# A change to a kernel

A Trainium2 kernel in raw Bass. Each change is traced through the code before it is run; then its result is given, and at the end why.

## The inputs

From the reference program:

~~~python
D_MODEL = 1024
BATCH = 1
SEQ = 256
DEPTH = 2
EPS = 1e-6
ROPE_THETA = 10000.0
N_BRANCH = 3
LRU_WIDTH = 512
LRU_BLOCKS = 8
LRU_BLOCK = LRU_WIDTH // LRU_BLOCKS
LRU_CONV = 4
LRU_C = 8.0
RET_HEADS = 8
RET_DK = 64
RET_DV = 64
RET_CHUNK = 128
MLA_HEADS = 8
MLA_Q_RANK = 384
MLA_KV_RANK = 256
MLA_NOPE = 64
MLA_ROPE = 32
MLA_V = 64
ATTN_BLOCK = 128
D_FF = 2816
FFN_CONV = 3
IN_SIZES = (LRU_WIDTH, LRU_WIDTH,
            RET_HEADS * RET_DK, RET_HEADS * RET_DK, RET_HEADS * RET_DV, RET_HEADS * RET_DV,
            MLA_Q_RANK, MLA_KV_RANK, MLA_ROPE,
            N_BRANCH * D_MODEL)
N_IN = (2 * LRU_WIDTH + 2 * RET_HEADS * RET_DK + 2 * RET_HEADS * RET_DV
        + MLA_Q_RANK + MLA_KV_RANK + MLA_ROPE + N_BRANCH * D_MODEL)
kernel_name = "hybrid_lru_retention_mla_convglu"
~~~

The reference program's inputs, by name, type and shape:

~~~text
x: float32 [1, 256, 1024]
c: float32 [1, 1024]
positions: int32 [1, 256]
ada_w: float32 [2, 1024, 6144]
ada_b: float32 [2, 6144]
mix_pre_g: float32 [2, 1024]
mix_post_g: float32 [2, 1024]
w_in: float32 [2, 1024, 6816]
lru_conv_w: float32 [2, 4, 512]
lru_conv_b: float32 [2, 512]
lru_wa: float32 [2, 8, 64, 64]
lru_ba: float32 [2, 512]
lru_wx: float32 [2, 8, 64, 64]
lru_bx: float32 [2, 512]
lru_lambda: float32 [2, 512]
lru_wo: float32 [2, 512, 1024]
ret_wo: float32 [2, 512, 1024]
mla_q_norm_g: float32 [2, 384]
mla_w_uq: float32 [2, 384, 768]
mla_kv_norm_g: float32 [2, 256]
mla_w_ukv: float32 [2, 256, 1024]
mla_wo: float32 [2, 512, 1024]
w_out: float32 [2, 1024, 1024]
ffn_pre_g: float32 [2, 1024]
ffn_post_g: float32 [2, 1024]
ffn_w_up: float32 [2, 1024, 5632]
ffn_conv_w: float32 [2, 3, 5632]
ffn_conv_b: float32 [2, 5632]
ffn_w_down: float32 [2, 2816, 1024]
~~~

## The kernel

This version passes the check below. Parts that the changes do not touch are left out, as marked.

~~~python
from contextlib import ExitStack
import numpy as np
import concourse.bass as bass
from concourse import mybir
P = 128
F32 = mybir.dt.float32
F32R = mybir.dt.float32r
I32 = mybir.dt.int32
ACT = mybir.ActivationFunctionType
ALU = mybir.AluOpType
AX_X = mybir.AxisListType.X
EPS = 1e-6
ROPE_THETA = 10000.0
# ... lines 14 to 21 left out
    def at(self, l, k):
        return l * self.n + k
def constants(seq):
    f = np.arange(P)
    ident = np.eye(P)
    same_head = (f[:, None] // 64 == f[None, :] // 64).astype(np.float64)
# ... lines 28 to 42 stand in the diff
    diff = t - s
# ... lines 44 to 55 stand in the diff
     ("mla_q_norm_g", 3), ("mla_kv_norm_g", 2)],
    [("tap2", 44), ("ffn_conv_b", 44), ("lru_conv_w", 16), ("lru_conv_b", 4), ("lru_ba", 4), ("lru_bx", 4),
# ... lines 58 to 62 left out
def vectors(inputs):
    L = inputs["ada_b"].shape[0]
    packed = np.zeros((P, L, NPAR), np.float32)
    for vecs in VECTORS:
        for name, cnt in vecs:
            a = inputs["ffn_conv_w"][:, int(name[3])] if name.startswith("tap") else inputs[name]
            packed[:, :, COL[name]:COL[name] + cnt] = np.asarray(a).reshape(L, cnt, P).transpose(2, 0, 1)
    return packed
def first_rows(ada_w):
    w = np.asarray(ada_w)[0]
    d = w.shape[0]
    tiles = w[:, :d].reshape(d // P, P, d // P, P).transpose(2, 1, 0, 3).reshape(d // P, P, d)
    return np.ascontiguousarray(tiles[[0, 1, 4, 5]])
def trunk_kernel(nc, A, consts, out):
    L, N_ADA, D = A["ada_rows"].shape
    T = A["x"].shape[1]
# ... lines 79 to 95 left out
    def win(l, c0, cols):
        return A["w_in"][bass.ds(l, 1)].rearrange("a (k p) n -> p (a k) n", p=P)[:, :, c0:c0 + cols]
    def rows(name, l, k0, k1, c0, cols):
        return A[name][bass.ds(l, 1)].rearrange("a (k p) n -> p (a k) n", p=P)[:, k0:k1, c0:c0 + cols]
    mixer_blocks = []
    J = {}
    def block(name, src, k, cols):
        J[name] = len(mixer_blocks)
        mixer_blocks.append((src, k, cols))
# ... lines 105 to 147 left out
        before = [b for b in range(j) if SLOT[b] == SLOT[j]]
# ... lines 149 to 152 left out
    with ctx:
# ... lines 154 to 157 left out
        def sig(name, per_layer):
            return Sig(sem(name), per_layer)
        PS = ctx.enter_context(nc.psum_tensor("banks", [P, 8, 512], F32))
# ... lines 161 to 190 left out
        AB = sb("AB", [P, 8, T])
        CD = sb("CD", [P, 8, T])
        EF = sb("EF", [P, 8, T])
        tmp = sb("tmp", [P, 5, T])
        lat = sb("lat", [P, 5, T])
# ... lines 196 to 201 stand in the diff
        o_home = [sb(n, [P, k * T + 64], F32R) for n, k in (("oa_hi", 4), ("oa_lo", 4), ("ob_hi", 5), ("ob_lo", 5))]
        def o_views(start):
# ... lines 204 to 207 left out
        pos_i = kr[:].bitcast(I32)
        def piece(i, n=P):
            return cst[:, i:i + n]
# ... lines 211 to 218 stand in the diff
        def PC(l, name, i=0, n=1):
            return par[:, l, col[name] + i:col[name] + i + n]
# ... lines 221 to 227 left out
        tables_in = sem("tables_in")
# ... lines 229 to 245 left out
        y_ps = sig("y_ps", 6)
        p_ss, p_pt, p_sq, p_rs, p_y = sig("p_ss", 8), sig("p_pt", 4), sig("p_sq", 4), sig("p_rs", 4), sig("p_y", 8)
# ... lines 248 to 254 stand in the diff
        lx_c0, lx_c, lg_ev = sig("lx_c0", 2), sig("lx_c", 12), sig("lg_ev", 2)
        lr_ps, lr_ev = sig("lr_ps", 4), sig("lr_ev", 2)
# ... lines 257 to 262 left out
        cn, cn_hi, cn_lo = sig("cn", 1), sig("cn_hi", 1), sig("cn_lo", 1)
# ... lines 264 to 271 stand in the diff
        m_ohi, m_olo = sig("m_ohi", 2), sig("m_olo", 2)
        my_ps, mg_ps = sig("my_ps", 6), sig("mg_ps", 6)
        mg_th, mg_y, m_acc = sig("mg_th", 12), sig("mg_y", 12), sig("m_acc", 12)
# ... lines 275 to 278 left out
        def ada0_buf(t):
            def half(b, i):
                return b[:, 4 * i:4 * i + 4, :].rearrange("p a b -> p (a b)")
            return (raw[:, 1, 0:D], raw[:, 1, D:2 * D], raw[:, 2, 0:D], raw[:, 2, D:2 * D], half(EF, 0), half(EF, 1), half(AB, 0),
                    half(AB, 1), half(CD, 0), half(CD, 1), grow[:], half(h32, 1), adw[:, 0, :], adw[:, 1, :],
                    half(lat, 0), half(tmp, 0))[t]
        ON_PE = (0, 2, 8, 10)
# ... lines 286 to 307 left out
        def kv_parts(t, l, j, packed):
            v = t[:, at_slot(l, j), :].bitcast(F32) if packed == "read" else t[:, at_slot(l, j), :]
            if packed:
                v = v.rearrange("p (k two h n) -> p k two h n", k=KVK, two=2, h=HEADS)
                return [v[:, :, i] for i in range(2)]
            v = v.rearrange("p (k h two n) -> p k h two n", k=KVK, two=2, h=HEADS)
# ... lines 314 to 326 left out
        def rope_rows(h):
            r = (64 if h % 2 == 0 else 0) + 32 * (h % 4 // 2)
            return slice(r, r + 32)
# ... lines 330 to 334 left out
        def _(sp):
            sp.dma_start(ccol[:, 0, :], A["c_cols"]).then_inc(c_in, 16)
            sp.dma_start(cst[:, 0:NFIRST], consts[:, 0:NFIRST]).then_inc(cst_in, 16)
            sp.dma_start(x[:], A["x"].rearrange("o (c p) d -> p (o c) d", p=P)).then_inc(x_in, 16)
            for n in range(ADA0):
                row = D * (n % 2) + P * (n // 2)
                src = A["ada_first"][ON_PE.index(n)] if n in ON_PE else A["ada_rows"][0, row:row + P, :]
                sp.dma_start(ada0_buf(n), src).then_inc(ada0_landed(n)[0], 16)
                if n == 3:
                    sp.dma_start(par[:, 0, 2 * P:], A["vectors"][:, 0, 2 * P:]).then_inc(vec_in, 16)
# ... lines 345 to 350 stand in the diff
                        continue
                    if l > 0 or previous(j) >= 0:
                        sp.wait_ge(lo_ready.s, lo_ready.at(l, RING + previous(j) + 1))
                    if l == 0 and j in (1, 2):
                        sp.wait_ge(ada0_used, j)
                        sp.wait_ge(ada0_red, j)
                    sp.sem_inc(sp_tick, 1)
                    sp.dma_start(block_shape(raw, l, j), src(l)).then_inc(slot_in(l, j), 16)
                    if l == 0 and j == 2:
# ... lines 360 to 365 stand in the diff
                            for b in range(2):
                                blockw = A[name][bass.ds(l, 1)].rearrange("a (i b) h k -> (a b) h i k", b=2)[b]
                                sp.dma_start(wbd[64 * b:64 * b + 64, m, :, 64 * b:64 * b + 64], blockw).then_inc(wbd_in.s, 16)
                def up(l, c0, n):
                    return A["ffn_w_up"][bass.ds(l, 1)].rearrange("a (k p) n -> p (a k) n", p=P)[:, :, bass.ds(c0, n)]
                def load(j_wait, j, kind, src):
                    sp.wait_ge(lo_ready.s, lo_ready.at(l, j_wait))
                    sp.sem_inc(sp_tick, 1)
                    sp.dma_start(ffn_shape(raw, at_slot(l, j), kind), src).then_inc(slot_in(l, j), 16)
                def load_last(j, kind, src):
                    load(RING + previous(j) + 1, j, kind, src)
# ... lines 377 to 379 left out
                with sp.Fori(1, PAIRS - 2) as i:
# ... lines 381 to 391 left out
            for n in range(2 * TC):
                c, cols = n // 2, slice(512 * (n % 2), 512 * (n % 2) + 512)
                sp.wait_ge(x_ready.s, x_ready.at(L, n + 1))
                sp.dma_start(out_v[:, c, cols], x[:, c, cols]).then_inc(out_done, 16)
            sp.wait_ge(out_done, 32 * TC)
# ... lines 397 to 417 left out
        def _(act):
# ... lines 419 to 443 left out
            def split_hi(l, j, dst, src):
                act.wait_ge(*landed(l, j))
                slot_free(l, j)
                A_(dst, src, ACT.Copy).then_inc(hi_ready.s, 1)
# ... lines 448 to 472 left out
            def square(l, n, c, half):
# ... lines 474 to 479 left out
                if half == 0:
                    A_(part[:, 0, c:c + 1], sums[:, 0, c, 0:1], ACT.Identity, scale=1.0 / D, bias=eps).then_inc(n_pt.s, 1)
# ... lines 482 to 497 left out
            def post_square(l, ph, c, half):
# ... lines 499 to 506 left out
                if half == 0:
                    A_(part[:, 1, c:c + 1], sums[:, 1, c, 0:1], ACT.Identity, scale=1.0 / D, bias=eps).then_inc(p_pt.s, 1)
# ... lines 509 to 549 left out
            def flat2(t, i):
                return t[:, 2 * i:2 * i + 2, :].rearrange("p a b -> p (a b)")
# ... lines 552 to 567 left out
            for l in range(L):
                split_block(l, 3)
                if l == 0:
                    act.dma_start(cst[:, NFIRST:NCONST], consts[:, NFIRST:NCONST]).then_inc(tables_in, 16)
# ... lines 572 to 593 left out
                def gained(dst, src, name, i):
                    return A_(dst, src, ACT.Copy, scale=PC(l, name, i))
                product_done(act, l, J[("c", 0)])
# ... lines 597 to 603 stand in the diff
                gained(ob_hi[:, 2, :], PS[:, 6, 0:T], "mla_q_norm_g", 2).then_inc(cq_hi.s, 1)
                gained(lat[:, 3, :], PS[:, 6, T:2 * T], "mla_kv_norm_g", 0).then_inc(ckv_ev.s, 1)
                A_(flat2(tmp, 1), PS[:, 6, :], ACT.Square).then_inc(c_sq.s, 1)
# ... lines 607 to 609 left out
                gained(lat[:, 4, :], PS[:, 2, 0:T], "mla_kv_norm_g", 1).then_inc(ckv_ev.s, 1)
                A_(tmp[:, 4, :], PS[:, 2, 0:T], ACT.Square).then_inc(c_sq.s, 1)
# ... lines 612 to 615 left out
                for t in range(4):
                    a = A_(decays[:, t, :], h32[:, 4 + t, :], ACT.Exp, scale=PC(l, "-8sp", t))
                a.then_inc(l_at.s, 1)
                for t in range(4):
                    a = A_(h32[:, 4 + t, :], h32[:, 4 + t, :], ACT.Tanh, scale=PC(l, "8sp", t))
# ... lines 621 to 625 left out
                A_(flat2(CD, 2), PS[:, 4, :], ACT.Tanh, scale=0.5).then_inc(g_th.s, 1)
                split_block(l, 14)
                act.wait_ge(cs_ps.s, cs_ps.at(l, 1))
                A_(lat_sd[:, 0:2], PS[:, 6, 0:2], ACT.Sqrt, scale=1.0 / (QR * SCALE ** 2), bias=q_eps)
                A_(lat_sd[:, 2:4], PS[:, 6, 2:4], ACT.Sqrt, scale=1.0 / KVR, bias=eps).then_inc(cs_sd.s, 1)
                act.wait_ge(l_v.s, l_v.at(l, 1))
                A_(h32[:, 4:8, :], h32[:, 4:8, :], ACT.Sqrt, bias=tiny).then_inc(l_mult.s, 1)
                product_done(act, l, J[("g", 1)])
                A_(flat2(CD, 3), PS[:, 2, :], ACT.Tanh, scale=0.5).then_inc(g_th.s, 1)
                split_block(l, 15)
                act.wait_ge(cn.s, cn.at(l, 1))
                A_(ob_hi[:, 3:5, :], lat[:, 3:5, :], ACT.Copy).then_inc(cn_hi.s, 1)
                product_done(act, l, J[("lg", 0)])
                A_(flat2(EF, 2), PS[:, 4, :], ACT.Gelu_apprx_tanh).then_inc(lg_ev.s, 1)
                split_block(l, 16)
                def q_out(i):
                    act.wait_ge(uq_ps.s, uq_ps.at(l, i + 1))
                    A_(flat2(AB, i), PS[:, (2, 6)[i], :], ACT.Copy).then_inc(uq_ev.s, 1)
                product_done(act, l, J[("lg", 1)])
                A_(flat2(EF, 3), PS[:, 6, :], ACT.Gelu_apprx_tanh).then_inc(lg_ev.s, 1)
# ... lines 646 to 651 left out
                for i in range(2):
                    act.wait_ge(rs_av.s, rs_av.at(l, 4 * i + 4))
                    A_(flat2(lat, i), PS[:, (3, 1)[i], :], ACT.Square).then_inc(rv_sq.s, 1)
                split_block(l, 19)
                def k_out(i):
                    act.wait_ge(uk_ps.s, uk_ps.at(l, i + 1))
                    A_(flat2(CD, i), PS[:, (2, 6)[i], :], ACT.Copy).then_inc(uk_ev.s, 1)
                k_out(0)
                for i in range(2):
                    act.wait_ge(rv_ps.s, rv_ps.at(l, i + 1))
                    A_(var_sd[:, i, :], PS[:, (5, 0)[i], 0:8], ACT.Sqrt, bias=eps).then_inc(rv_sd.s, 1)
                    if i == 0:
                        k_out(1)
                for i in range(2):
                    act.wait_ge(rv_rc.s, rv_rc.at(l, i + 1))
                    A_(flat2(lat, i).rearrange("p (a b) -> p a b", b=64), var_rc[:, i, :].unsqueeze(2).to_broadcast([P, 8, 64]),
                       ACT.Copy).then_inc(rv_x.s, 1)
                split_block(l, 20)
                for c in range(TC):
# ... lines 671 to 675 left out
                    A_(flat2(CD, 2 + c), PS[:, (2, 6)[c], :], ACT.Copy).then_inc(uv_ev.s, 1)
                for i in range(2):
                    act.wait_ge(r_o.s, r_o.at(l, i + 1))
                    A_(flat2(oa_hi, i), flat2(tmp, i), ACT.Copy).then_inc(r_ohi.s, 1)
                def gate(m):
# ... lines 681 to 686 left out
                    A_(flat2(lat, m % 2), PS[:, gate_bank(m), :], ACT.Tanh, scale=0.5).then_inc(mg_th.s, 1)
# ... lines 688 to 694 left out
                def transposed(p):
# ... lines 696 to 698 left out
                    A_(ptb[:], PS[:, 3:5, 0:384], ACT.Copy).then_inc(s_tev.s, 1)
# ... lines 700 to 707 left out
                def merged_hi(i):
# ... lines 709 to 713 left out
                    A_(flat2(lb_hi if i < 2 else la_hi, i % 2), flat2(h32, i), ACT.Copy, scale=0.5).then_inc(m_hi.s, 1)
# ... lines 715 to 753 left out
                def gelu(i):
                    act.wait_ge(up_c.s, up_c.at(l, i * 2 + 1))
                    A_(flat2(EF, 0), flat2(EF, 0), ACT.Gelu_apprx_tanh).then_inc(f_gl.s, 1)
                def hidden_hi(i):
                    act.wait_ge(f_t.s, f_t.at(l, i + 1))
                    A_(hidden_tile(i)[0], flat2(tmp, 0), ACT.Copy).then_inc(f_hi.s, 1)
# ... lines 760 to 808 left out
        def _(dve):
# ... lines 810 to 832 left out
            def softplus(stage):
# ... lines 834 to 839 left out
                elif stage == 1:
                    dve.wait_ge(sp_a, 1)
                    V.tensor_scalar(spt[:, 3], spt[:, 2], 1.0, None, ALU.add).then_inc(sp_d, 1)
# ... lines 843 to 868 left out
            def split_lo(l, j, dst, whole, hi):
                dve.wait_ge(hi_ready.s, hi_ready.at(l, j + 1))
                V.tensor_tensor(dst, whole, hi, ALU.subtract).then_inc(lo_ready.s, 1)
# ... lines 872 to 900 left out
            def inverse_rms(l, n, c):
# ... lines 902 to 904 left out
                V.tensor_scalar(diag[:, c, :], ident, st[:, 4 + c:5 + c], None, ALU.mult).then_inc(n_dg.s, 1)
            def shift_scale(l, ph):
                dve.wait_ge(ada_red.s, l * (2 * NT) + NT * ph)
                V.tensor_tensor(mod[:, 0:2 * DK], mraw[:, DK:3 * DK], PC(l, "ada_b", 24 * ph, 2 * DK),
                                ALU.add).then_inc(mod_evac.s, 1)
# ... lines 910 to 924 left out
            def gate_column(l, ph):
                dve.wait_ge(ada_red.s, l * (2 * NT) + (NT * ph + DK))
                V.tensor_tensor(mod[:, 2 * DK:], mraw[:, 0:DK], PC(l, "ada_b", 24 * ph + 2 * DK, DK),
                                ALU.add).then_inc(gate_evac.s, 1)
# ... lines 929 to 937 left out
            def residual(l, ph, c):
# ... lines 939 to 942 left out
                for half in range(2):
# ... lines 944 to 946 left out
                    V.scalar_tensor_tensor(x[:, c, cols], y, st[:, 10 + c:11 + c], x[:, c, cols], ALU.mult,
                                           ALU.add).then_inc(x_ready.s, 1)
# ... lines 949 to 984 left out
            def flat2(t, i):
                return t[:, 2 * i:2 * i + 2, :].rearrange("p a b -> p (a b)")
# ... lines 987 to 994 left out
            def first_modulation(half):
                ks, bias = slice(4 * half, 4 * half + 4), PC(0, "ada_b", 0, 2 * DK)
                on_pe, on_dve = slice(4 * half, 4 * half + 2), slice(4 * half + 2, 4 * half + 4)
                dve.wait_ge(ada0_used, 2 * half + 2)
                V.tensor_tensor(mod[:, on_pe], PS[:, (7, 5)[half], 2 * P:2 * P + 2], bias[:, on_pe], ALU.add)
                dve.wait_ge(ada0_red, 6 * half + 6)
                V.tensor_tensor(mod[:, on_dve], mraw[:, on_dve], bias[:, on_dve], ALU.add)
                V.tensor_tensor(mod[:, 8 + 4 * half:12 + 4 * half], mraw[:, 8 + 4 * half:12 + 4 * half], bias[:, 8 + 4 * half:12 + 4 * half],
                                ALU.add).then_inc((mod0_evac, mod_evac.s)[half], 1)
                dve.wait_ge((mod0_evac, mod_evac.s)[half], 1)
                V.scalar_tensor_tensor(hscale[:, ks], mod[:, 8 + 4 * half:12 + 4 * half], 1.0, PC(0, "mix_pre_g", 4 * half, 4),
                                       ALU.add, ALU.mult).then_inc((mod0_ready, mod_ready.s)[half], 1)
# ... lines 1007 to 1024 left out
            def centred_values(l, c):
# ... lines 1026 to 1030 left out
                V.tensor_reduce(vsum[:, c, :], heads, AX_X, ALU.add).then_inc(v_ev.s, 1)
                dve.wait_ge(v_ev.s, v_ev.at(l, 2 * c + 1))
                V.scalar_tensor_tensor(flat2(CD, c).rearrange("p (h n) -> p h n", n=64), vsum[:, c, :].unsqueeze(2).to_broadcast([P, 8, 64]),
                                       -1.0 / 64, heads, ALU.mult, ALU.add).then_inc(v_ev.s, 1)
# ... lines 1035 to 1041 left out
            for l in range(L):
                def rope_bank(i):
                    return PS[:, (2, 4, 5, 0)[i], :].rearrange("p (a b) -> p a b", a=2)
# ... lines 1045 to 1058 stand in the diff
                    step(V.tensor_copy(rs2[:, 0], pos_i))
                    angles(sinr, cosr, inv_ret)
# ... lines 1061 to 1074 left out
                if l == 0:
                    angles(sinm, cosm, inv_mla)
                    softplus(0)
                mixer_split(l, 8)
                def ret_scores(h):
                    dve.wait_ge(rs_ps.s, rs_ps.at(l, h + 1))
                    if h >= 2:
                        dve.wait_ge(rs_av.s, rs_av.at(l, h - 1))
# ... lines 1083 to 1088 stand in the diff
                        d = 3 - tap
                        for b in range(2):
# ... lines 1091 to 1093 left out
                            V.scalar_tensor_tensor(EF[:, t, d:T], PS[:, (3, 1)[i], T * b:T * b + T - d],
                                                   PC(l, "lru_conv_w", 4 * tap + t), EF[:, t, d:T], ALU.mult,
                                                   ALU.add).then_inc(lx_c.s, 1)
                def silu(i):
                    dve.wait_ge(g_th.s, g_th.at(l, i + 1))
                    V.scalar_tensor_tensor(flat2(CD, 2 + i), flat2(CD, 2 + i), 1.0, PS[:, (4, 2)[i], :], ALU.add,
# ... lines 1100 to 1122 left out
                def rotary_key_parts():
                    product_done(dve, l, J[("c", 2)])
                    dve.wait_ge(c_sq.s, c_sq.at(l, 3))
# ... lines 1126 to 1134 stand in the diff
                dve.wait_ge(lr_ev.s, lr_ev.at(l, 2))
                V.tensor_tensor(h32[:, 0:4, :], h32[:, 0:4, :], EF[:, 0:4, :], ALU.mult).then_inc(l_ix.s, 1)
# ... lines 1137 to 1145 left out
                V.scalar_tensor_tensor(h32[:, 4:8, :], EF[:, 0:4, :], 1.0, h32[:, 4:8, :], ALU.add, ALU.mult).then_inc(l_v.s, 1)
# ... lines 1147 to 1150 left out
                V.tensor_tensor(lat[:, 3:5, :], lat[:, 3:5, :], PS[:, 6, 0:T].unsqueeze(1).to_broadcast([P, 2, T]),
# ... lines 1152 to 1158 left out
                V.tensor_tensor(ob_lo[:, 3:5, :], lat[:, 3:5, :], ob_hi[:, 3:5, :].bitcast(F32), ALU.subtract).then_inc(cn_lo.s, 1)
# ... lines 1160 to 1167 left out
                def lru_scan(t):
                    dve.wait_ge(l_u.s, l_u.at(l, 1))
                    V.tensor_tensor_scan(EF[:, t, :], decays[:, t, :], EF[:, t, :], 0.0, ALU.mult, ALU.add).then_inc(l_h.s, 1)
# ... lines 1171 to 1178 left out
                def rotary_q_parts():
                    product_done(dve, l, J[("uq", 1)])
                    dve.wait_ge(rs_av.s, rs_av.at(l, 8))
                    ps = PS[:, 4, :].rearrange("p (a b) -> p a b", a=2)
# ... lines 1183 to 1192 stand in the diff
                def group_norm(i):
                    dve.wait_ge(rv_bc.s, rv_bc.at(l, i + 1))
                    dve.wait_ge(g_ev.s, g_ev.at(l, i + 1))
                    V.tensor_tensor(flat2(tmp, i), flat2(CD, 2 + i), PS[:, (5, 0)[i], :], ALU.mult).then_inc(r_yn.s, 1)
                    dve.wait_ge(r_yn.s, r_yn.at(l, i + 1))
                    V.scalar_tensor_tensor(flat2(tmp, i), PS[:, (3, 1)[i], :], 0.5, flat2(tmp, i), ALU.mult,
                                           ALU.mult).then_inc(r_o.s, 1)
                def ret_low(i):
                    dve.wait_ge(r_ohi.s, r_ohi.at(l, i + 1))
                    V.tensor_tensor(flat2(oa_lo, i), flat2(tmp, i), flat2(oa_hi, i).bitcast(F32), ALU.subtract).then_inc(r_olo.s, 1)
# ... lines 1203 to 1212 left out
                def softmax_scores(p):
# ... lines 1214 to 1216 left out
                    V.tensor_tensor(pbuf[:], PS[:, 3:5, 0:384], mask.unsqueeze(1).to_broadcast([P, 2, 3 * P]),
                                    ALU.add).then_inc(s_m.s, 1)
# ... lines 1219 to 1226 left out
                def attended(c):
# ... lines 1228 to 1232 left out
                    V.tensor_tensor(AB[:, 4 + 2 * c:6 + 2 * c, :].rearrange("p a (h n) -> p (a h) n", n=64),
                                    PS[:, 1 + c, :].rearrange("p (h n) -> p h n", n=64),
                                    srec[:, c, :].unsqueeze(2).to_broadcast([P, HEADS, 64]), ALU.mult).then_inc(s_n.s, 1)
                def attended_low(c):
                    dve.wait_ge(m_ohi.s, m_ohi.at(l, c + 1))
                    cs = slice(P * c, P * c + P)
                    V.tensor_tensor(oa_lo[:, :, cs], PS[:, (3, 4)[c], :].rearrange("p (a b) -> p a b", a=4),
                                    oa_hi[:, :, cs].bitcast(F32), ALU.subtract).then_inc(m_olo.s, 1)
                def merge(m):
# ... lines 1242 to 1247 left out
                    dve.wait_ge(mg_th.s, mg_th.at(l, m + 1))
                    if b == 0:
                        V.scalar_tensor_tensor(flat2(h32, i), flat2(lat, m % 2), 1.0, y, ALU.add, ALU.mult).then_inc(mg_y.s, 1)
# ... lines 1251 to 1253 left out
                    t = flat2(EF, 2 + m % 2)
                    V.scalar_tensor_tensor(t, flat2(lat, m % 2), 1.0, y, ALU.add, ALU.mult).then_inc(mg_y.s, 1)
                    dve.wait_ge(mg_y.s, mg_y.at(l, m + 1))
                    V.tensor_tensor(flat2(h32, i), flat2(h32, i), t, ALU.add).then_inc(m_acc.s, 1)
                def merged_lo(i):
                    dve.wait_ge(m_hi.s, m_hi.at(l, i + 1))
                    hi, lo = (lb_hi, lb_lo) if i < 2 else (la_hi, la_lo)
                    V.scalar_tensor_tensor(flat2(lo, i % 2), flat2(h32, i), 0.5, flat2(hi, i % 2).bitcast(F32), ALU.mult,
# ... lines 1262 to 1315 left out
                def hidden(i):
                    dve.wait_ge(f_gl.s, f_gl.at(l, i + 1))
                    dve.wait_ge(up_c.s, up_c.at(l, i * 2 + 2))
                    V.tensor_tensor(flat2(tmp, 0), flat2(EF, 1), flat2(EF, 0), ALU.mult).then_inc(f_t.s, 1)
                def hidden_lo(i):
                    dve.wait_ge(f_hi.s, f_hi.at(l, i + 1))
                    hi, lo = hidden_tile(i)
                    V.tensor_tensor(lo, flat2(tmp, 0), hi.bitcast(F32), ALU.subtract).then_inc(f_lo.s, 1)
# ... lines 1324 to 1381 left out
        def _(pe):
            MM = nc.tensor.matmul
# ... lines 1384 to 1390 left out
            def flat2(t, i):
                return t[:, 2 * i:2 * i + 2, :].rearrange("p a b -> p (a b)")
# ... lines 1393 to 1400 left out
            def gate_rows(l, ph, i, bank):
                pe.wait_ge(gcol_ready.s, gcol_ready.at(l, ph + 1))
                for k in range(4):
                    g = gcol[:, 4 * i + k:4 * i + k + 1].to_broadcast([P, P])
                    ins = MM(PS[:, bank, P * k:P * k + P], g, ident, start=True, stop=True)
                ins.then_inc(grow_ps.s, 1)
            def keep_going(bank, count):
                for _ in range(count):
                    MM(PS[:, bank, 0:2 * P], ident, cst[:, 0:2 * P], start=True, stop=True)
# ... lines 1410 to 1413 left out
            def h_pair(k, cs=slice(0, T)):
# ... lines 1415 to 1426 left out
            def first_modulation(n):
# ... lines 1428 to 1430 left out
                for k in range(DK):
                    ins = MM(PS[:, (7, 5)[half], col:col + 1], ada0_buf(n)[:, P * k:P * k + P], ccol[:, 2, k:k + 1],
# ... lines 1433 to 1435 left out
            for k in range(DK):
                ins = MM(PS[:, k // 4, P * (k % 4):P * (k % 4) + P], ccol[:, 2, k:k + 1].to_broadcast([P, P]), ident, start=True,
# ... lines 1438 to 1447 left out
            for l in range(L):
                def v_product(c, i):
# ... lines 1450 to 1453 left out
                    for k in range(4):
                        kk = 4 * i + k
                        ins = mm3(PS[:, (6, 3)[c], :], (wh[:, k, :], wl[:, k, :]), h_pair(kk, slice(P * c, P * c + P)),
# ... lines 1457 to 1468 left out
                    v_product(1, 0)
# ... lines 1470 to 1489 stand in the diff
                    for b in range(2):
                        t = 2 * (i % 2) + b
                        ins = MM(PS[:, (5, 0, 3, 1)[i], T * b:T * b + T], wbd[:, i // 2, t, :], EF[:, t, :], start=True, stop=True)
# ... lines 1493 to 1499 stand in the diff
                lru_gate(2)
                lru_gate(3)
                def ret_score(h):
                    r = slice(64 * (h % 2), 64 * (h % 2) + 64)
                    q, k = AB[r, h // 2, :], AB[r, 4 + h // 2, :]
# ... lines 1505 to 1507 left out
                    MM(PS[:, bank, 0:T], k[:, 0:P], q, start=True, stop=True)
                    MM(PS[:, bank, T:T + P], k[:, P:T], q[:, P:T], start=True, stop=True).then_inc(rs_ps.s, 1)
                def ret_av(h):
                    pe.wait_ge(rs_p.s, rs_p.at(l, h + 1))
                    r = slice(64 * (h % 2), 64 * (h % 2) + 64)
# ... lines 1513 to 1515 left out
                    MM(y, v[:, 0, 64 * h:64 * h + 64], pb[:, 0:T], start=True, stop=False)
                    MM(y[:, P:T], v[:, 1, 64 * h:64 * h + 64], pb[:, T:T + P], start=False, stop=True).then_inc(rs_av.s, 1)
# ... lines 1518 to 1525 stand in the diff
                pe.wait_ge(c_sq.s, c_sq.at(l, 3))
                pe.wait_ge(cq_lo.s, cq_lo.at(l, 2))
                for part, chunks in enumerate((range(QK), range(QK, 5))):
                    for c in range(TC):
                        for i in chunks:
# ... lines 1531 to 1537 stand in the diff
                    ins = MM(PS[:, 6, P * c:P * c + P], lat_rc[:, TC + c:TC + c + 1].to_broadcast([P, P]), ident,
                             start=True, stop=True)
# ... lines 1540 to 1557 left out
                def uq(i):
# ... lines 1559 to 1561 left out
                    sg = (g_ev, lg_ev)[i]
                    pe.wait_ge(sg.s, sg.at(l, 2))
                    if i == 0:
                        pe.wait_ge(lg_ev.s, lg_ev.at(l, 1))
                    for t in range(3):
                        ps = PS[:, (2, 6)[i], T * t:T * t + T] if t < 2 else PS[:, 4, T * i:T * i + T]
                        cols = slice(P * t, P * t + P)
# ... lines 1569 to 1580 left out
                wh, wl = (t[:, at_slot(l, j), :].rearrange("p (k two n) -> p k two n", k=KVK, two=2) for t in (w_hi, w_lo))
                def uk(i):
                    pe.wait_ge(uq_ev.s, uq_ev.at(l, i + 1))
                    for b in range(2):
                        t = 2 * i + b
                        for k in range(KVK):
                            ins = mm3(PS[:, (2, 6)[i], T * b:T * b + T], (wh[:, k, 0, P * t:P * t + P], wl[:, k, 0, P * t:P * t + P]),
# ... lines 1588 to 1593 stand in the diff
                            n = 2 * (2 * t + c)
                            ins = MM(PS[:, (5, 0)[i], n:n + 2], lat[:, 2 * i + t, P * c:P * c + P], mean64[:, 0:P:64],
                                     start=True, stop=True)
                    ins.then_inc(rv_ps.s, 1)
                def head_scales(i):
                    pe.wait_ge(rv_x.s, rv_x.at(l, i + 1))
                    wide = flat2(lat, i)
                    for n in range(2 * TC):
                        ins = nc.tensor.transpose(PS[:, (5, 0)[i], P * n:P * n + P], wide[:, P * n:P * n + P], ident)
                    ins.then_inc(rv_bc.s, 1)
                pe.wait_ge(cn_lo.s, cn_lo.at(l, 1))
# ... lines 1605 to 1613 stand in the diff
                    for k in range(KVK):
                        cs = slice(P * c, P * c + P)
# ... lines 1616 to 1619 left out
                def mla_scores(p):
                    if p >= 1:
                        pe.wait_ge(s_tev.s, s_tev.at(l, p))
                    for qs, ks, out_cols in ((slice(0, P), slice(0, P), slice(0, P)), (slice(P, T), slice(0, T), slice(P, 3 * P))):
                        for h in (2 * p, 2 * p + 1):
                            r = slice(64 * (h % 2), 64 * (h % 2) + 64)
                            MM(PS[:, (3, 4)[h % 2], out_cols], AB[r, h // 2, qs], CD[r, h // 2, ks], start=True, stop=False)
                        for h in (2 * p, 2 * p + 1):
                            r = rope_rows(h)
                            ins = MM(PS[:, (3, 4)[h % 2], out_cols], AB[r, 4 + h // 4, qs], kr[r, ks], start=False, stop=True)
                    ins.then_inc(s_ps.s, 1)
                def mla_transpose(p):
                    pe.wait_ge(s_e.s, s_e.at(l, p + 1))
                    for b in range(2):
                        for i in range(3):
                            ins = nc.tensor.transpose(PS[:, (3, 4)[b], P * i:P * i + P], pbuf[:, b, P * i:P * i + P], ident)
                    ins.then_inc(s_tp.s, 1)
                def mla_av(p):
                    pe.wait_ge(s_tev.s, s_tev.at(l, p + 1))
                    v = CD[:, 4:8, :].rearrange("p (c a) b -> p c (a b)", c=2)
                    for h in (2 * p, 2 * p + 1):
                        pt, cols = ptb[:, h % 2, :], slice(64 * h, 64 * h + 64)
                        MM(PS[:, 1, cols], pt[:, 0:P], v[:, 0, cols], start=True, stop=True)
                        MM(PS[:, 2, cols], pt[:, P:2 * P], v[:, 0, cols], start=True, stop=False)
                        ins = MM(PS[:, 2, cols], pt[:, 2 * P:3 * P], v[:, 1, cols], start=False, stop=True)
                    ins.then_inc(s_av.s, 1)
                def mla_features(c):
                    pe.wait_ge(s_n.s, s_n.at(l, c + 1))
                    o = AB[:, 4 + 2 * c:6 + 2 * c, :].rearrange("p a b -> p (a b)")
                    for t in range(4):
                        ins = nc.tensor.transpose(PS[:, (3, 4)[c], P * t:P * t + P], o[:, P * t:P * t + P], ident)
                    ins.then_inc(m_tp.s, 1)
                def merge_y(b, i, wj):
# ... lines 1653 to 1657 left out
                    for t in range(2):
                        cols = slice(P * (2 * (i % 2) + t), P * (2 * (i % 2) + t) + P)
# ... lines 1660 to 1662 left out
                    return ins
                def merge_gate(m, tiles=(0, 1)):
# ... lines 1665 to 1672 stand in the diff
                            ins = mm3(PS[:, gate_bank(m), T * t:T * t + T],
                                      (wh[:, k, P * t:P * t + P], wl[:, k, P * t:P * t + P]), h_pair(k), k == 0, k == DK - 1)
                    if tiles[-1] == 1:
                        ins.then_inc(blk_used.s if m % 2 == 0 else mg_ps.s, 1)
                def merge_product(m):
                    b, i = m // 4, m % 4
                    wj = J[("wo", b, i // 2)]
                    if i == 0:
                        sg, n = ((r_olo, 2), (l_olo, 1), (m_olo, 2))[b]
                        pe.wait_ge(sg.s, sg.at(l, n))
# ... lines 1683 to 1686 left out
                        merge_y(b, i, wj).then_inc(blk_used.s, 2)
                merge_gate(0)
# ... lines 1689 to 1694 stand in the diff
                mla_scores(0)
                merge_product(1)
# ... lines 1697 to 1721 left out
                def out_proj(i, c):
                    hi, lo = (lb_hi, lb_lo) if i < 2 else (la_hi, la_lo)
                    wh, wl = weights(l, J[("out", i)])
                    cs = slice(P * c, P * c + P)
                    for half in range(2):
                        ns = slice(512 * half, 512 * half + 512)
# ... lines 1728 to 1753 left out
                def down_proj(i, slot, j_done, first, last, c):
# ... lines 1755 to 1759 left out
                    for half in range(2):
                        ns = slice(512 * half, 512 * half + 512)
                        for k in range(2):
                            cs = slice(T * k + P * c, T * k + P * c + P)
# ... lines 1764 to 1829 left out
~~~

## The check

Each version is built for the chip and then run in the instruction-level simulator with its race detector on. The run must end, and the outputs must be finite and agree with the reference within bounds. A version can fail by a data race, a semaphore race, a deadlock, NaN or inf, wrong values, a read of memory that it has not written, or a refusal by the build. The simulator fills memory that was never written with NaN and refuses most reads of bytes that still belong to an earlier tile.

## Change 1, to the kernel above

~~~diff
--- before.py
+++ after.py
@@ -28,15 +28,6 @@
     center = ident - same_head / 64.0
     mean64 = same_head / 64.0
     ones = np.ones((P, P))
-    def rotation(dim):
-        half = dim // 2
-        r = np.zeros((P, P))
-        for m in range(P):
-            if m % dim < half:
-                r[m + half, m] = -1.0
-            else:
-                r[m - half, m] = 1.0
-        return r
     t = np.arange(seq)[None, :]
     s = np.arange(P)[:, None]
     log_gamma = np.log1p(-(2.0 ** (-5.0 - np.arange(HEADS))))
@@ -44,12 +35,12 @@
     decay = [np.where(diff >= 0, np.exp(np.maximum(diff, 0) * g), 0.0) * 64 ** -0.5 for g in log_gamma]
     diag = np.where(np.arange(P)[None, :] <= np.arange(P)[:, None], 0.0, -1e30)
     mask = np.concatenate([diag, np.zeros((P, P)), diag], axis=1)
-    inv_ret = (ROPE_THETA ** (-np.arange(0, 64, 2) / 64.0))[f % 32][:, None]
-    inv_mla = (ROPE_THETA ** (-np.arange(0, 32, 2) / 32.0))[f % 16][:, None]
+    inv_ret = ((ROPE_THETA ** (-np.arange(0, 64, 2) / 64.0))[f % 32] * np.where(f % 64 < 32, 1.0, -1.0))[:, None]
+    inv_mla = ((ROPE_THETA ** (-np.arange(0, 32, 2) / 32.0))[f % 16] * np.where(f % 32 < 16, 1.0, -1.0))[:, None]
     eps = np.full((P, 1), EPS)
     q_eps = np.full((P, 1), EPS * 96)
     tiny = np.full((P, 1), TINY)
-    parts = [ident, ones, inv_ret, inv_mla, eps, q_eps, tiny, center, mean64, rotation(64), rotation(32), *decay, mask]
+    parts = [ident, ones, inv_ret, inv_mla, eps, q_eps, tiny, center, mean64, *decay, mask]
     return np.concatenate(parts, axis=1).astype(np.float32)
 VECTORS = [
     [("tap0", 44), ("tap1", 44), ("ffn_pre_g", 8), ("mix_post_g", 8), ("ffn_post_g", 8),
@@ -196,6 +187,7 @@
         pbuf = sb("pbuf", [P, 2, 384])
         ptb = sb("ptb", [P, 2, 384])
         kr = sb("kr", [P, T])
+        turned_q = ptb[:].rearrange("p a b -> p (a b)")[:, 0:2 * T].rearrange("p (a b) -> p a b", a=2)
         rot_tmp = pbuf[:].rearrange("p a b -> p (a b)")[:, 0:2 * T].rearrange("p (a b) -> p a b", a=2)
         rs2 = ptb[:, :, 0:T]
         decays = grow[:].rearrange("p (a b) -> p a b", b=T)
@@ -211,8 +203,8 @@
         NFIRST = 2 * P + 5
         ident, ones = piece(0), piece(P)
         inv_ret, inv_mla, eps, q_eps, tiny = (piece(2 * P + i, 1) for i in range(5))
-        center, mean64, rot_r, rot_m = (piece(NFIRST + P * i) for i in range(4))
-        c0 = NFIRST + 4 * P
+        center, mean64 = (piece(NFIRST + P * i) for i in range(2))
+        c0 = NFIRST + 2 * P
         decay = cst[:, c0:c0 + HEADS * T].rearrange("p (h t) -> p h t", h=HEADS)
         mask = piece(c0 + HEADS * T, 3 * P)
         col = {**COL, "-8sp": P + 120, "8sp": P + 124}
@@ -248,7 +240,8 @@
         wbd_in = sig("wbd_in", 64)
         v_ps, v_ev = sig("v_ps", 1), sig("v_ev", 4)
         g_th, g_ev = sig("g_th", 2), sig("g_ev", 2)
-        rot_ps, rot_t, rot_c, rope = sig("rot_ps", 4), sig("rot_t", 4), sig("rot_c", 4), sig("rope", 4)
+        rot_t, rot_c, rope = sig("rot_t", 4), sig("rot_c", 4), sig("rope", 4)
+        turn_in = [sig(f"turn_in{i}", 128) for i in range(2)]
         rs_ps, rs_p, rs_av = sig("rs_ps", 8), sig("rs_p", 8), sig("rs_av", 8)
         rv_sq, rv_ps, rv_sd, rv_rc, rv_x, rv_bc = (sig(n, 2) for n in ("rv_sq", "rv_ps", "rv_sd", "rv_rc", "rv_x", "rv_bc"))
         r_yn, r_o, r_ohi, r_olo = sig("r_yn", 2), sig("r_o", 2), sig("r_ohi", 2), sig("r_olo", 2)
@@ -264,8 +257,8 @@
         uq_ps, uq_ev = sig("uq_ps", 2), sig("uq_ev", 2)
         uk_ps, uk_ev = sig("uk_ps", 2), sig("uk_ev", 2)
         uv_ps, uv_ev = sig("uv_ps", 1), sig("uv_ev", 2)
-        kt_ps, kt_t, kt_c, kt = (sig(n, 1) for n in ("kt_ps", "kt_t", "kt_c", "kt"))
-        qt_ps, qt_t, qt_c, qt = (sig(n, 1) for n in ("qt_ps", "qt_t", "qt_c", "qt"))
+        kt_in, kt_t, kt_c, kt = sig("kt_in", 128), *(sig(n, 1) for n in ("kt_t", "kt_c", "kt"))
+        qt_in, qt_t, qt_c, qt = sig("qt_in", 128), *(sig(n, 1) for n in ("qt_t", "qt_c", "qt"))
         s_ps, s_m, s_max, s_neg = (sig(n, 4) for n in ("s_ps", "s_m", "s_max", "s_neg"))
         s_e, s_tp, s_tev, s_av = (sig(n, 4) for n in ("s_e", "s_tp", "s_tev", "s_av"))
         s_rc, s_n, m_tp = sig("s_rc", 1), sig("s_n", 2), sig("m_tp", 2)
@@ -345,6 +338,14 @@
                 if n == 7:
                     j, (src, k, cols) = 0, mixer_blocks[0]
                     sp.dma_start(block_shape(raw, 0, j), src(0)).then_inc(slot_in(0, j), 16)
+            def halves_turned(dst, src, half, landed_sig):
+                for p in range(0, P, half):
+                    q = p ^ half
+                    sp.dma_start(dst[p:p + half], src[q:q + half]).then_inc(landed_sig.s, 16)
+            def turn(l, i):
+                two = slice(2 * (i % 2), 2 * (i % 2) + 2)
+                sp.wait_ge(rot_t.s, rot_t.at(l, i + 1))
+                halves_turned(lat[:, two, :], tmp[:, two, :], 32, turn_in[i % 2])
             for l in range(L):
                 for j, (src, k, cols) in enumerate(mixer_blocks):
                     if l == 0 and j == 0:
@@ -360,6 +361,14 @@
                         sp.dma_start(pos_i, A["positions"][0, :].partition_broadcast(P)).then_inc(pos_in, 16)
                         sp.dma_start(par[:, 0, 0:2 * P], A["vectors"][:, 0, 0:2 * P]).then_inc(vec_in, 16)
                         sp.dma_start(par[:, 1, :], A["vectors"][:, 1, :]).then_inc(vec_in, 16)
+                    for i in {7: (0,), 8: (1,), 10: (2, 3)}.get(j, ()):
+                        turn(l, i)
+                    if j == 15:
+                        sp.wait_ge(kt_t.s, kt_t.at(l, 1))
+                        halves_turned(lat[:, 1, :], lat[:, 0, :], 16, kt_in)
+                    if j == 21:
+                        sp.wait_ge(qt_t.s, qt_t.at(l, 1))
+                        halves_turned(turned_q, rot_tmp, 16, qt_in)
                     if j == 4:
                         sp.wait_ge(wbd_zero, 1)
                         for m, name in enumerate(("lru_wa", "lru_wx")):
@@ -597,7 +606,7 @@
                 for i in range(2):
                     a = gained(ob_hi[:, i, :], PS[:, 4, T * i:T * i + T], "mla_q_norm_g", i)
                 a.then_inc(cq_hi.s, 1)
-                act.wait_ge(rot_ps.s, rot_ps.at(l, 4))
+                act.wait_ge(rope.s, rope.at(l, 4))
                 A_(flat2(tmp, 0), PS[:, 4, :], ACT.Square).then_inc(c_sq.s, 1)
                 split_block(l, 11)
                 product_done(act, l, J[("c", 1)])
@@ -1045,14 +1054,15 @@
                 def rope_parts(i):
                     product_done(dve, l, J[("q", 0)] + i)
                     if i >= 2:
-                        dve.wait_ge(rot_ps.s, rot_ps.at(l, i - 1))
+                        dve.wait_ge(turn_in[i % 2].s, turn_in[i % 2].at(l, 64))
                     two = tmp[:, 2 * (i % 2):2 * (i % 2) + 2, :]
                     V.tensor_tensor(AB[:, 2 * i:2 * i + 2, :], rope_bank(i), twice(cosr), ALU.mult).then_inc(rot_c.s, 1)
                     V.tensor_tensor(two, rope_bank(i), twice(sinr), ALU.mult).then_inc(rot_t.s, 1)
                 def rope_sum(i):
-                    dve.wait_ge(rot_ps.s, rot_ps.at(l, i + 1))
+                    dve.wait_ge(turn_in[i % 2].s, turn_in[i % 2].at(l, 64 * (i // 2) + 64))
                     dve.wait_ge(rot_c.s, rot_c.at(l, i + 1))
-                    V.tensor_tensor(AB[:, 2 * i:2 * i + 2, :], AB[:, 2 * i:2 * i + 2, :], rope_bank(i), ALU.add).then_inc(rope.s, 1)
+                    V.tensor_tensor(AB[:, 2 * i:2 * i + 2, :], AB[:, 2 * i:2 * i + 2, :], lat[:, 2 * (i % 2):2 * (i % 2) + 2, :],
+                                    ALU.add).then_inc(rope.s, 1)
                 if l == 0:
                     dve.wait_ge(vec_in, 48)
                     dve.wait_ge(pos_in, 16)
@@ -1083,6 +1093,8 @@
                     b = (5, 0)[h % 2]
                     V.tensor_tensor(pbuf[:, h % 2, 0:T], PS[:, b, 0:T], decay[:, h, :], ALU.mult)
                     V.tensor_tensor(pbuf[:, h % 2, T:T + P], PS[:, b, T:T + P], decay[:, h, 0:P], ALU.mult).then_inc(rs_p.s, 1)
+                if l == 0:
+                    dve.wait_ge(tables_in, 16)
                 def lru_taps(i):
                     dve.wait_ge(lx_c0.s, lx_c0.at(l, i + 1))
                     for tap in range(3):
@@ -1126,9 +1138,9 @@
                     V.tensor_tensor(kr[:], PS[:, 2, T:2 * T], cosm[:], ALU.mult).then_inc(kt_c.s, 1)
                     V.tensor_tensor(lat[:, 0, :], PS[:, 2, T:2 * T], sinm[:], ALU.mult).then_inc(kt_t.s, 1)
                 def rotary_key_sum():
-                    dve.wait_ge(kt_ps.s, kt_ps.at(l, 1))
+                    dve.wait_ge(kt_in.s, kt_in.at(l, 128))
                     dve.wait_ge(kt_c.s, kt_c.at(l, 1))
-                    V.tensor_tensor(kr[:], kr[:], PS[:, 2, 0:T], ALU.add).then_inc(kt.s, 1)
+                    V.tensor_tensor(kr[:], kr[:], lat[:, 1, :], ALU.add).then_inc(kt.s, 1)
                 dve.wait_ge(trig_ready, 4)
                 rotary_key_parts()
                 mixer_split(l, 13)
@@ -1183,10 +1195,9 @@
                     V.tensor_tensor(AB[:, 4:6, :], ps, twice(cosm), ALU.mult).then_inc(qt_c.s, 1)
                     V.tensor_tensor(rot_tmp, ps, twice(sinm), ALU.mult).then_inc(qt_t.s, 1)
                 def rotary_q_sum():
-                    dve.wait_ge(qt_ps.s, qt_ps.at(l, 1))
+                    dve.wait_ge(qt_in.s, qt_in.at(l, 128))
                     dve.wait_ge(qt_c.s, qt_c.at(l, 1))
-                    V.tensor_tensor(AB[:, 4:6, :], AB[:, 4:6, :], PS[:, 4, :].rearrange("p (a b) -> p a b", a=2),
-                                    ALU.add).then_inc(qt.s, 1)
+                    V.tensor_tensor(AB[:, 4:6, :], AB[:, 4:6, :], turned_q, ALU.add).then_inc(qt.s, 1)
                 def variance(i):
                     dve.wait_ge(rv_sd.s, rv_sd.at(l, i + 1))
                     V.reciprocal(var_rc[:, i, :], var_sd[:, i, :]).then_inc(rv_rc.s, 1)
@@ -1470,20 +1481,13 @@
                 v_product(1, 1)
                 for i in range(4):
                     two_tiles(l, J[("q", 0)] + i, (2, 4, 5, 0)[i])
-                def rotate(i):
-                    if i == 0:
-                        pe.wait_ge(tables_in, 16)
-                        pe.wait_ge(v_ev.s, v_ev.at(l, 4))
+                def heads_taken(i):
                     pe.wait_ge(rot_c.s, rot_c.at(l, i + 1))
                     pe.wait_ge(rot_t.s, rot_t.at(l, i + 1))
-                    MM(PS[:, (2, 4, 5, 0)[i], :], rot_r, flat2(tmp, i % 2), start=True, stop=True).then_inc(rot_ps.s, 1)
-                rotate(0)
-                rotate(1)
+                pe.wait_ge(v_ev.s, v_ev.at(l, 4))
                 two_tiles(l, J[("lx", 0)], 3)
-                rotate(2)
                 two_tiles(l, J[("lx", 1)], 1)
-                rotate(3)
-                pe.wait_ge(rope.s, rope.at(l, 2))
+                heads_taken(1)
                 two_tiles(l, J[("c", 0)], 4)
                 two_tiles(l, J[("c", 1)], 6)
                 def lru_gate(i):
@@ -1493,7 +1497,7 @@
                     ins.then_inc(lr_ps.s, 1)
                 pe.wait_ge(wbd_in.s, wbd_in.at(l, 64))
                 pe.wait_ge(lx_c.s, lx_c.at(l, 12))
-                pe.wait_ge(rope.s, rope.at(l, 4))
+                heads_taken(3)
                 lru_gate(0)
                 lru_gate(1)
                 two_tiles(l, J[("c", 2)], 2)
@@ -1518,8 +1522,7 @@
                 pe.wait_ge(c_sq.s, c_sq.at(l, 1))
                 pe.wait_ge(cq_lo.s, cq_lo.at(l, 1))
                 two_tiles(l, J[("g", 0)], 4)
-                pe.wait_ge(kt_t.s, kt_t.at(l, 1))
-                MM(PS[:, 2, 0:T], rot_m, lat[:, 0, :], start=True, stop=True).then_inc(kt_ps.s, 1)
+                pe.wait_ge(rope.s, rope.at(l, 4))
                 pe.wait_ge(lr_ev.s, lr_ev.at(l, 1))
                 ret_score(0)
                 ret_score(1)
@@ -1531,7 +1534,8 @@
                             ins = MM(PS[:, 6, TC * part + c:TC * part + c + 1], tmp[:, i, P * c:P * c + P], ones[:, 0:1],
                                      start=i == chunks[0], stop=i == chunks[-1])
                 ins.then_inc(cs_ps.s, 1)
-                pe.wait_ge(kt.s, kt.at(l, 1))
+                pe.wait_ge(kt_t.s, kt_t.at(l, 1))
+                pe.wait_ge(kt_c.s, kt_c.at(l, 1))
                 two_tiles(l, J[("g", 1)], 2)
                 pe.wait_ge(cs_rc.s, cs_rc.at(l, 1))
                 for c in range(TC):
@@ -1588,6 +1592,8 @@
                                       (ob_hi[:, QK + k, :], ob_lo[:, QK + k, :]), k == 0, k == KVK - 1)
                     ins.then_inc(uk_ps.s, 1)
                 def head_means(i):
+                    if l == 0 and i == 0:
+                        pe.wait_ge(tables_in, 16)
                     pe.wait_ge(rv_sq.s, rv_sq.at(l, i + 1))
                     for t in range(2):
                         for c in range(TC):
@@ -1605,9 +1611,6 @@
                 uk(0)
                 head_means(0)
                 uk(1)
-                pe.wait_ge(qt_c.s, qt_c.at(l, 1))
-                pe.wait_ge(qt_t.s, qt_t.at(l, 1))
-                MM(PS[:, 4, :], rot_m, rot_tmp.rearrange("p a b -> p (a b)"), start=True, stop=True).then_inc(qt_ps.s, 1)
                 head_means(1)
                 for c in range(TC):
                     pe.wait_ge(uk_ev.s, uk_ev.at(l, c + 1))
@@ -1665,8 +1668,10 @@
                     gj = J[("gate", m // 4, m % 4)]
                     if tiles[0] == 0:
                         ready(l, gj)
-                        sg, n = ((qt, 1), (r_o, 1), (uv_ev, 2), (mg_th, 2))[m] if m < 4 else (mg_th, m - 1)
+                        sg, n = ((qt_t, 1), (r_o, 1), (uv_ev, 2), (mg_th, 2))[m] if m < 4 else (mg_th, m - 1)
                         pe.wait_ge(sg.s, sg.at(l, n))
+                        if m == 0:
+                            pe.wait_ge(qt_c.s, qt_c.at(l, 1))
                     wh, wl = weights(l, gj)
                     for t in tiles:
                         for k in range(DK):
@@ -1689,6 +1694,7 @@
                 merge_gate(1)
                 merge_product(0)
                 pe.wait_ge(kt.s, kt.at(l, 1))
+                pe.wait_ge(qt.s, qt.at(l, 1))
                 pe.wait_ge(uk_ev.s, uk_ev.at(l, 2))
                 pe.wait_ge(uv_ev.s, uv_ev.at(l, 2))
                 pe.wait_ge(mg_th.s, mg_th.at(l, 1))
~~~

### Trace

1. Hunks in order.
- `constants`: `rotation` and its two matrices go, and `inv_ret`/`inv_mla` get a sign.
- Buffers: `turned_q` names the first 512 of `ptb`'s 768 columns.
- Pieces: `center, mean64` stay, and `c0` drops by 2P.
- Semaphores: `rot_ps`, `kt_ps`, `qt_ps` go; `turn_in0/1`, `kt_in`, `qt_in` come, 128 per layer each.
- SP: `halves_turned`, `turn`, calls at j = 7, 8, 10, 15, 21.
- ACT: waits `rope` 4 in place of `rot_ps` 4.
- DVE: `rope_parts` waits for `turn_in`, `rope_sum`, `rotary_key_sum`, `rotary_q_sum` read SBUF copies, and a `tables_in` wait is added.
- PE: rotation matmuls go, waits change at banks 2, 4, 5, 0 and 3, and `head_means`, `merge_gate` and `mla_scores` change their waits.

2. Is the arithmetic the same? The old product gave out[m] = -t[m+32] for m%64 < 32 and t[m-32] otherwise, with t = x·sin. Now `inv_ret` is negative on rows with f%64 >= 32, so there t = -x·sin, while cos is even. `q = p ^ half` gives row blocks 0<-32, 32<-0, 64<-96, 96<-64. Row 0 receives -x[32]·sin and row 32 receives +x[0]·sin, as before. For half = 16, rows 0<-16 and 16<-0, and the sign comes from `f % 32 < 16`. Both agree. `angles` now takes negative angles; its range reduction is left out, so its behaviour for negative input cannot be confirmed.

3. Constant layout. `parts` ends `center, mean64, *decay, mask`, and `c0 = NFIRST + 2 * P` matches. NFIRST is 2P+5: ident, ones and five columns. NCONST's definition is left out.

4. Who waits for the tables? PE lost its early `tables_in` wait. The PE reader printed is `mean64` in `head_means`, where `if l == 0 and i == 0` now waits. DVE reads `decay` in `ret_scores` and `mask` in `softmax_scores`; the new wait stands at statement level, before the first of the score calls that depend on `rs_ps`. `rs_ps` cannot rise before `ret_score`, far later on PE. Left-out users of `center` cannot be checked.

5. Semaphore counts. `range(0, 128, 32)` has 4 trips of 16, giving 64 per turn; turns 0 and 2 share `turn_in0`, so 128 per layer. With half = 16 there are 8 trips, 128. Layer 0: `rope_sum(0)` waits 64, `rope_sum(2)` waits 128; layer 1: 192 and 256. Could turn 2's increments satisfy a wait for turn 0? Turn 2 is issued after `rot_t` 3, set in `rope_parts(2)`, which itself waited `turn_in[0]` at 64. All four DMAs of turn 0 had landed by then, so each full count is met as the DMA page of the Trainium skill demands.

6. Buffers of the turns. `rope_parts(2)` overwrites `tmp[:, 0:2]`, and its 64 wait means turn 0 has finished reading. Turn 2 overwrites `lat[:, 0:2]`, which `rope_sum(0)` reads. SP waits only `rot_t` 3, so this is safe if `rope_sum(0)` stands before `rope_parts(2)` on DVE. Those calls are left out; the same holds for sum 1 and parts 3. This stays an open place.

7. `lat` as an early modulation buffer: `ada0_buf(14)` is `half(lat, 0)`, tile 14, not in `ON_PE`. `first_modulation(1)` on DVE waits `ada0_red` 12, which covers all twelve such tiles, and `tmp` (tile 15) already had to be free before `rot_t`. Where that function is called is not printed, but `mod_ready` gates the normalised input from which the q product comes.

8. ACT after the rope. `A_(flat2(tmp, 0), PS[:, 4, :], ACT.Square)` overwrites tmp read by turn 2; `rope` 4 follows turns 2 and 3. `gained(lat[:, 3, :]...)` overwrites what `rope_sum(3)` read, again after `rope` 4. Both are closed by the replaced wait.

9. PE banks. Bank 4 (c0) was read by `rope_parts(1)`; `heads_taken(1)` waits `rot_c` 2 and `rot_t` 2. Banks 5 and 0 (`lru_gate` 0, 1) were rope banks 2, 3, covered by `heads_taken(3)`. Bank 2 (c2) is covered too, as the counts are cumulative. Bank 3 (`lx0`) and bank 6 (`c1`) held the values, and `v_ev` 4 still precedes them. `ret_score` reads AB after `rope` 4, now waited just before it. For g1 in bank 2, `kt_t` and `kt_c` cover DVE and `c_sq` 3 covers ACT.

10. Key rotation. `lat[:, 1, :]` is written by SP after `kt_t`; `rotary_key_parts` waited `c_sq` 3, which follows `rope` 4, so `rope_sum(2)` is done. Next writer: ACT's Square into `lat[:, 0:2]` after `rs_av` 4. Nothing there names `kt`. In the earlier version PE waited `kt` before g1 and before the bank 6 broadcast, which the `cn` multiply on DVE needs; DVE therefore has `rotary_key_sum` ahead of `cn`, and its call was not moved. ACT waits `cn` before that Square. The ordering follows, DMA reads included, since the sum waits the full 128.

11. Query rotation. `turned_q` in `ptb` is read by `rotary_q_sum`; `mla_scores(0)` is preceded by the new `qt` wait, and ACT's write of `ptb` in `transposed` follows the transpose chain from those scores. `rot_tmp` in `pbuf` is next written by `softmax_scores`, after `s_ps`, hence after `qt`. `merge_gate(0)` takes bank 4 (the rotary q source) after `qt_t` and `qt_c`. Closed.

12. Can SP stall the loads for ever? Each turn comes after its own load j and holds back j+1 onward. Split 11 on ACT now waits `rope` 4, which needs turns 2 and 3, issued after load 10; load 11 comes next, so no cycle. Turn 0 needs the q product of an early block, long loaded. `kt` at j = 15: `rotary_key_parts` precedes `mixer_split(l, 13)`, and blocks 13 to 15 are loaded before SP blocks. Whether load 15 needs a split that stands behind `rotary_key_sum` depends on the slot map, left out; with three slots it needs split 12, already issued. `qt` at 21 would need split 18, and ACT's printed split 19 follows the squares. The positions fit such a ring with no cycle found.

13. Operand legality. All new DMAs go SBUF to SBUF between F32 tiles, with partitions in dim 0 and rows of contiguous columns. The DVE adds now have two SBUF inputs starting at partition 0, so the different-quadrant hazard does not arise. No two transposing DMAs exist here. Semaphore use rises by one net; the total is not printed.

14. Weighing. The riskiest new access is turn 2's write of `lat[:, 0:2]` against `rope_sum(0)`, resting on an unseen call order; next come the slot map's effect on SP and the range reduction for negative angles. The `lat[:, 1, :]` reuse closes through `act.wait_ge(cn.s, cn.at(l, 1))`, and the tmp reuse through `dve.wait_ge(turn_in[i % 2].s, turn_in[i % 2].at(l, 64))`. Nothing printed fails, so a pass is the forecast.

Verdict before the run: it passes the check (chance of passing: 71 in 100).

### Result

The version failed with a data race.

~~~text
RaceCondition: Single-core race (core 0)
WRITE(lat) without proper synchronization with prior op READ(lat) which is DVE instruction #69, but this WRITE is only synchronized with DVE instructions through #68. The current op is SDMA packets on HWDGE queue of SP (qSPDynamicHW) engines 0,1,2,3,4,5,6,7,8,9,10,11,12,13,14,15 (#46 on engine 0).
Prior Instruction I-1975 : DVE TensorTensor wait:S[rot_c]>=1 out=[dt.float32@AB_set:[[2048, 128], [1, 512]]] in=[dt.float32@AB_set:[[2048, 128], [1, 512]], dt.float32@lat_set:[[1280, 128], [1, 512]]] op=AluOpType.add  update:S[rope]++1
Current Instruction I-124 :  SP DMACopy wait:S[rot_t]>=3 out=[dt.float32@lat_set:[[1280, 32], [1, 512]]] in=[dt.float32@tmp_set+40960:[[1280, 32], [1, 512]]] queue=qSPDynamicHW mode=Copy oob_is_err=True cce_op=AluOpType.bypass single_packet=False ant_dge_precooked=False  update:S[turn_in0]+=16
~~~

## Trying a fix

Steps 6 and 14 already found this fault. DVE #69, waiting `rot_c` 1, is `rope_sum(0)` reading `lat`. The SDMA write, with source `tmp` at 32 rows × 1280 = 40960, is turn 2's first copy; its `rot_t` 3 reaches only #68. `turn` must also wait `rope` `i - 1`, covering turn 3.

~~~diff
--- before.py
+++ after.py
@@ -346,4 +346,6 @@
                 two = slice(2 * (i % 2), 2 * (i % 2) + 2)
                 sp.wait_ge(rot_t.s, rot_t.at(l, i + 1))
+                if i >= 2:
+                    sp.wait_ge(rope.s, rope.at(l, i - 1))
                 halves_turned(lat[:, two, :], tmp[:, two, :], 32, turn_in[i % 2])
             for l in range(L):
~~~

`rope` 1 and 2 are raised by the sums that read the halves of `lat` which turns 2 and 3 overwrite, so both writes become ordered. Those sums need only turns 0 and 1, issued at loads 7 and 8, so SP should not wait in a cycle. No semaphore or buffer is added. The remaining risk is a second fault hidden behind the first: the later turns into `ptb`, the slot ring, or the range reduction of negative angles. Chance of passing: 71 in 100.

The patched version passed the check.

The run confirms that `rope` `i - 1` closes the reported pair and that the patched version has no deadlock or other fault that this check reports; the patched version was not run on a chip. The patch cures the fault and keeps the whole change. It gives up only the overlap of turn 2 or 3 with the add still reading its half of `lat`, and SP's later loads queue behind that wait. The wait of turn 3 was not tested alone.

## Why change 1 failed

The rule is in the Trainium skill's overview, "Trainium Architecture — The Big Picture": engines run in parallel, and unsynchronised access to the same memory is a real hazard. Before the change each product of `rotate(i)` went to its own PSUM bank, so no later `rotate` overwrote what `rope_sum(0)` or `rope_sum(1)` read; the later product in bank 4 stood behind a wait for `rope` 2. On a chip the copy could replace head data before the add has read it (not run); whether it does depends on timing.

The trace in hindsight. Step 6 stopped short, and the forecast in step 14 is where that went wrong. Step 6 found the right pair, then made it safe on the condition that `rope_sum(0)` stands before `rope_parts(2)` on DVE and left the place open; step 14 still forecast a pass.

What step 6 did not weigh is a printed hint of the order: the wait of `rope_parts(2)` on `turn_in0` at 64 would be redundant if `rope_sum(0)`, which waits for the same count, stood before it. Writing out the pair as writer turn 2, reader `rope_sum(0)`, signal `rope` 1, waiter none, would have shown that SP had no wait of its own on the read, and that only the unprinted call order on DVE could cover it. The message shows that the order was the unsafe one.

Step 8 closes `tmp` and `lat[:, 3, :]` soundly through `rope` 4, but that wait guards later writers and does nothing for turns 2 and 3. Turn 3 against `rope_sum(1)` likewise had no printed wait on the reader, though the message does not show whether call order covered it; the patched version covers it with `rope` 2.

To carry over. When a result moves from a PSUM bank per step to an SBUF buffer shared by steps i and i + 2, check that the writer of step i + 2 is ordered after the instruction that reads step i. A wait on that reader's semaphore does this, and so does a wait that reaches it through a later compute instruction of the reader's engine. The readiness of the writer's own source is enough only where it is raised after that read.
